# A change to a kernel

A Trainium2 kernel in Tile. Each change is traced through the code before it is run; then its result is given, and at the end why.

## The inputs

From the reference program:

~~~python
D_MODEL = 1024
BATCH = 1
SEQ = 2048
DEPTH = 1
CHUNK = 64
QBLOCK = 128
HEAD_DIM = 64
MIX_WIDTH = D_MODEL
A_HEADS = 4
A_WIDTH = A_HEADS * 2 * HEAD_DIM
B_HEADS = 8
B_WIDTH = B_HEADS * HEAD_DIM
IN_WIDTH = 6 * 512
D_FF = ((8 * D_MODEL // 3 + 255) // 256) * 256
PLE_DIM = 256
ROPE_THETA = 10000.0
LN_EPS = 1e-5
DEEPNORM_ALPHA = (2.0 * DEPTH) ** 0.25
DEEPNORM_BETA = (8.0 * DEPTH) ** -0.25
kernel_name = "hymba_diff_stickbreak_deepnorm_encoder"
_first_inputs = setup_inputs
_narrow_inputs = setup_inputs
~~~

The reference program's inputs, by name, type and shape:

~~~text
x: float32 [1, 2048, 1024]
p: float32 [1, 1, 2048, 256]
ln_emb_g: float32 [1024]
ln_emb_b: float32 [1024]
w_in: float32 [1, 1024, 3072]
lam_q1: float32 [1, 64]
lam_k1: float32 [1, 64]
lam_q2: float32 [1, 64]
lam_k2: float32 [1, 64]
subln_g: float32 [1, 128]
w_out: float32 [1, 1024, 1024]
ln1_g: float32 [1, 1024]
ln1_b: float32 [1, 1024]
w_ffn_gate: float32 [1, 1024, 2816]
w_ffn_up: float32 [1, 1024, 2816]
w_ffn_down: float32 [1, 2816, 1024]
ln2_g: float32 [1, 1024]
ln2_b: float32 [1, 1024]
w_ple_gate: float32 [1, 1024, 1024]
b_ple_gate: float32 [1, 1024]
w_ple_proj: float32 [1, 256, 1024]
ln3_g: float32 [1, 1024]
ln3_b: float32 [1, 1024]
~~~

## The kernel

This version passes the check below.

~~~python
import math
from contextlib import ExitStack
import numpy as np
import concourse.bass as bass
import concourse.tile as tile
from concourse import mybir
from concourse.masks import make_identity
F32 = mybir.dt.float32
F32R = mybir.dt.float32r
BF16 = mybir.dt.bfloat16
AF = mybir.ActivationFunctionType
ALU = mybir.AluOpType
AX = mybir.AxisListType
PSUM = bass.MemoryType.PSUM
DRAM = bass.MemoryType.DRAM
S = 2048
D = 1024
KT = D // 128
FF = 2816
NF = FF // 128
PLE = 256
TG = 512
NTG = S // TG
EPS = 1e-5
ALPHA = 2.0 ** 0.25
NEG = -1e30
LAM_INIT = 0.8 - 0.6 * math.exp(-0.3 * 0)
RS = 2.0 ** -11
PE = mybir.EngineType.PE
TAIL, GAP = 0.15, 4.0
LEADS = [(0.75, 3.0, (('b', 0, (0, 8), 1), ('a', (0, 1), (0, 4), 3), ('a', (2, 3), (0, 2), 1), ('a', (2, 3), (2, 4), 1))),
         (0.6, 3.0, (('b', 1, (0, 8), 1),)),
         (1.0, 5.0, (('a', (4, 5), (0, 4), 1), ('b', 2, (0, 4), 1))),
         (1.0, 5.0, (('b', 2, (4, 8), 1), ('a', (6, 7), (0, 4), 1))),
         (1.1, 3.0, (('b', 3, (0, 8), 1),))]
class Ring:
    def __init__(self, *pools):
        self.slots = [p for p, n in pools for _ in range(n)]
        self.sizes = dict((id(p), n) for p, n in pools)
        self.i = 0
    def tile(self, shape, dtype, name, tag):
        p = self.slots[self.i % len(self.slots)]
        self.i += 1
        return p.tile(shape, dtype, name=name, tag=tag, bufs=self.sizes[id(p)])
class Order:
    def __init__(self, tc):
        self.tc = tc
    def after(self, later, earlier):
        self.tc.add_manual_dep(later, earlier, mybir.DependencyInfo(
            mybir.DependencyClass.NoSync, mybir.DependencyReason.DATA), reason="Order")
    def traced(self, since):
        res = []
        for i in reversed(self.tc.nc.cur_bb.bb.instructions):
            if i.engine == PE:
                if i.name == since:
                    break
                res.append(i)
        return res
    def last(self):
        return next(i.name for i in reversed(self.tc.nc.cur_bb.bb.instructions) if i.engine == PE)
class Beside(Order):
    def __init__(self, tc, start, may):
        super().__init__(tc)
        self.start, self.may = start, may
        self.items, self.marks, self.kind = [], [], None
        self.end, self.pos, self.n = 0.0, 0.0, 0
    def lead(self, share, slack, items, cost=None, fresh=True):
        self.pos, self.items = self.end if fresh else min(self.pos, self.end), list(items)
        self.begin()
        self.share = share * (self.end - self.pos) / cost if cost else share
        self.pos -= self.share * slack
    def begin(self):
        while self.items and self.may(self.items[0]):
            item = self.items.pop(0)
            if item[0] != self.kind:
                self.kind = item[0]
                self.end += GAP
                if self.marks:
                    self.marks.append((self.end, self.marks[-1][1]))
            for c in self.start(*item[:3]):
                self.end += c * item[3]
                self.marks.append((self.end, self.last()))
    def fill(self, g):
        while True:
            self.begin()
            while self.n < len(self.marks) - 1 and self.marks[self.n + 1][0] <= self.pos:
                self.n += 1
            last = self.last()
            try:
                c = next(g)
            except StopIteration:
                return
            if self.marks and self.marks[self.n][0] <= self.pos:
                for i in self.traced(last):
                    self.after(i, self.marks[self.n][1])
            self.pos += self.share * c
class Tables(Order):
    def __init__(self, tc, scrap, src):
        super().__init__(tc)
        self.scrap, self.src = scrap, src
        self.func, self.gate, self.ops = None, None, []
    def run(self, func, **kw):
        act = self.tc.nc.scalar
        if func != self.func:
            g = act.activation(out=self.scrap, in_=self.src, func=func).ins
            for i in self.ops:
                self.after(g, i)
            self.func, self.gate, self.ops = func, g.name, []
        i = act.activation(func=func, **kw).ins
        self.after(i, self.gate)
        self.ops.append(i.name)
def trunk(tc, ctx, a, out):
    nc = tc.nc
    vec, act, pe, pool, sync = nc.vector, nc.scalar, nc.tensor, nc.gpsimd, nc.sync
    def f(t):
        return t.bitcast(F32)
    def pools(es, side="left"):
        return lambda n, bufs, **kw: es.enter_context(
            tc.tile_pool(name=n, bufs=bufs, reuse_waits="tile", side=side, **kw))
    const = ctx.enter_context(tc.tile_pool(name="const", bufs=1))
    dram = ctx.enter_context(tc.tile_pool(name="scratch", bufs=1, space=DRAM))
    h0_d = dram.tile([S, D], F32, name="h0_d")
    qA_d = dram.tile([8, 2, 64, S], F32, name="qA_d")
    kA_d = dram.tile([8, 2, 64, S], F32, name="kA_d")
    qB_d = dram.tile([8, 2, 64, S], F32, name="qB_d")
    kB_d = dram.tile([8, 2, 64, S], F32, name="kB_d")
    vA_d = dram.tile([S, 4, 2, 128], F32, name="vA_d")
    vB_d = dram.tile([S, 8, 2, 64], F32, name="vB_d")
    mix_d = dram.tile([KT, 128, S], F32, name="mix_d")
    hT_d = dram.tile([NTG - 1, KT, 128, 2, TG], F32, name="hT_d")
    ident = const.tile([128, 128], F32, name="ident")
    make_identity(nc, ident)
    identb = const.tile([128, 128], BF16, name="identb")
    vec.tensor_copy(identb, ident)
    maskA = const.tile([128, 64], BF16, name="maskA")
    pool.memset(maskA, 0.0)
    pool.memset(maskA[0:64], NEG)
    maskB = const.tile([128, 128], BF16, name="maskB")
    pool.memset(maskB, 0.0)
    pool.affine_select(out=maskB, in_=maskB, pattern=[[-1, 128]], base=-1, channel_multiplier=1,
                       compare_op=ALU.is_ge, fill=NEG)
    mhalf = const.tile([128, 4], F32, name="mhalf")
    pool.memset(mhalf, -0.5)
    epst = const.tile([128, 1], F32, name="epst")
    pool.memset(epst, EPS)
    ones = const.tile([128, 1], F32, name="ones")
    pool.memset(ones, 1.0)
    scrap = const.tile([128, 1], F32, name="scrap")
    pl = pools(ctx)
    rp, wpa, hp0 = pl("raw", 3), pl("wa", 5), pl("hT", 8)
    acc, gu, att, avp = (pl(n, b, space=PSUM) for n, b in (("acc", 2), ("gu", 2), ("att", 3), ("avp", 1)))
    four = Ring((acc, 2), (gu, 2))
    tables = Tables(tc, scrap, epst)
    def bank(p, shape, name):
        return p.tile(shape, F32, name=name, tag="bank")
    def mm3(ps, lh, ll, rh, rl, first, last):
        pe.matmul(ps, lh, rh, start=first, stop=False)
        pe.matmul(ps, lh, rl, start=False, stop=False)
        pe.matmul(ps, ll, rh, start=False, stop=last)
    def split(src, hi, lo, lo_eng=None, scale=None):
        if scale is None:
            act.activation(out=hi, in_=src, func=AF.Copy)
            (lo_eng or vec).tensor_tensor(out=lo, in0=src, in1=f(hi), op=ALU.subtract)
        else:
            act.activation(out=hi, in_=src, func=AF.Copy, scale=scale)
            (lo_eng or vec).scalar_tensor_tensor(out=lo, in0=src, scalar=scale, in1=f(hi),
                                                 op0=ALU.mult, op1=ALU.subtract)
    def load_gb(gp, *names):
        res = []
        for name in names:
            row = []
            for i in range(2):
                t = gp.tile([128, 512], F32, name="gb", tag="gb")
                sync.dma_start(out=t, in_=a[name][:, 512 * i:512 * i + 512].to_broadcast([128, 512]))
                row.append(t)
            res.append(row)
        return res
    hs = [slice(0, 512), slice(512, 1024)]
    def layer_norm(sp, src, dst, g, b):
        st = sp.tile([128, 2, 6], F32, name="st", tag="st")
        for j in range(2):
            vec.bn_stats(out=st[:, j], in_=src[:, hs[j]])
        mv = sp.tile([128, 2], F32, name="mv", tag="mv")
        vec.bn_aggr(out=mv, in_=st)
        rstd = sp.tile([128, 2], F32, name="rstd", tag="rstd")
        vec.tensor_scalar(out=rstd[:, 1:2], in0=mv[:, 1:2], scalar1=EPS, scalar2=None, op0=ALU.add)
        pool.tensor_tensor(out=rstd[:, 0:1], in0=rstd[:, 1:2], in1=mhalf[:, 0:1], op=ALU.pow)
        for j in range(2):
            vec.scalar_tensor_tensor(out=src[:, hs[j]], in0=src[:, hs[j]], scalar=mv[:, 0:1], in1=g[j],
                                     op0=ALU.subtract, op1=ALU.mult)
        for j in range(2):
            vec.scalar_tensor_tensor(out=dst[:, hs[j]], in0=src[:, hs[j]], scalar=rstd[:, 0:1], in1=b[j],
                                     op0=ALU.mult, op1=ALU.add)
    def to_T(hp, src_tiles, res):
        for k in range(KT):
            ps = bank(att, [128, TG], "ps")
            for j in (3, 0, 1, 2):
                pe.transpose(ps[:, 128 * j:128 * j + 128], src_tiles[j][:, 128 * k:128 * k + 128], ident)
            t = hp.tile([128, 2, TG], F32R, name="hT", tag="hT")
            split(ps, t[:, 0], t[:, 1])
            res.append(t)
            yield 0.44
    def load_w(wp, src, tag="w"):
        n = list(src.shape[1:])
        raw = rp.tile([128] + n, F32, name="raw", tag="raw")
        sync.dma_start(out=raw, in_=src)
        w = wp.tile([128, 2] + n, F32R, name="w", tag=tag)
        split(raw, w[:, 0], w[:, 1], lo_eng=pool)
        return w
    def drain(g):
        for _ in g:
            pass
    def merge(*streams):
        drain(merged(*streams))
    def merged(*streams):
        st = [[x[0], float(x[1]), 0.0, x[2] if len(x) > 2 else 0.0] for x in streams]
        while st:
            s = min(st, key=lambda s: s[3] + (1 - s[3]) * s[2] / s[1])
            try:
                cost = next(s[0])
                s[2] += cost
                yield cost
            except StopIteration:
                st.remove(s)
    def w_cols(wp, w0, n, tag="w"):
        if n == 512:
            return [load_w(wp, a["w_in"][128 * k:128 * k + 128, w0:w0 + n], tag) for k in range(KT)]
        ws = [load_w(wp, a["w_in"][256 * k:256 * k + 256, w0:w0 + n].rearrange("(r p) c -> p r c", p=128), tag)
              for k in range(KT // 2)]
        return [w[:, :, r] for w in ws for r in range(2)]
    def project(c, hT, tg, wp, op, pp, js=None, ws=None):
        c0 = tg * TG
        if c in (0, 1):
            cs = op.tile([128, 2, TG], F32, name="cs", tag="cs", bufs=1)
            sync.dma_start(out=cs[:, 0], in_=a["cos"][:, c0:c0 + TG])
            sync.dma_start(out=cs[:, 1], in_=a["sin"][:, c0:c0 + TG])
            dst = qA_d if c == 0 else kA_d
            for j in js:
                ws = ws or w_cols(wp, 512 * c + 256 * j, 256)
                ps = []
                for hf in range(2):
                    p_ = bank(pp, [128, TG], "pj")
                    m0 = 128 * hf
                    for k in range(KT):
                        mm3(p_, ws[k][:, 0, m0:m0 + 128], ws[k][:, 1, m0:m0 + 128],
                            hT[k][:, 0], hT[k][:, 1], k == 0, k == KT - 1)
                        yield 0.65
                    ps.append(p_)
                t = [op.tile([128, 2, TG], F32, name=f"rt{i}", tag="hl") for i in range(2)]
                for i in range(2):
                    vec.tensor_tensor(out=t[i][:, 0], in0=ps[i], in1=cs[:, i], op=ALU.mult)
                    vec.tensor_tensor(out=t[1 - i][:, 1], in0=ps[i], in1=cs[:, 1 - i], op=ALU.mult)
                pool.tensor_tensor(out=t[0][:, 0], in0=t[0][:, 0], in1=t[1][:, 0], op=ALU.subtract)
                pool.tensor_tensor(out=t[0][:, 1], in0=t[0][:, 1], in1=t[1][:, 1], op=ALU.add)
                for hf in range(2):
                    hl = op.tile([128, 2, TG], F32R, name="hl", tag="hl")
                    split(t[0][:, hf], hl[:, 0], hl[:, 1], scale=0.125 if c == 0 else None)
                    for s in range(2):
                        sync.dma_start(out=dst[4 * j:4 * j + 4, s, 32 * hf:32 * hf + 32, c0:c0 + TG],
                                       in_=f(hl[:, s]))
            return
        if c in (3, 4):
            dst = qB_d if c == 3 else kB_d
            for j in range(2):
                ws = w_cols(wp, 512 * c + 256 * j, 256)
                for m in range(2 * j, 2 * j + 2):
                    p_ = bank(pp, [128, TG], "pj")
                    m0 = 128 * (m % 2)
                    for k in range(KT):
                        mm3(p_, ws[k][:, 0, m0:m0 + 128], ws[k][:, 1, m0:m0 + 128],
                            hT[k][:, 0], hT[k][:, 1], k == 0, k == KT - 1)
                        yield 0.65
                    hl = op.tile([128, 2, TG], F32R, name="hl", tag="hl")
                    split(p_, hl[:, 0], hl[:, 1], scale=0.125 if c == 3 else None)
                    for s in range(2):
                        sync.dma_start(out=dst[2 * m:2 * m + 2, s, :, c0:c0 + TG], in_=f(hl[:, s]))
            return
        nh, hd, dst, n = (4, 128, vA_d, 512) if c == 2 else (4, 64, vB_d, 256)
        for i in range(512 // n):
            if n == 256:
                ws = w_cols(wp, 512 * c + n * i, n)
            for j in range(4):
                p_ = bank(pp, [128, n], "pj")
                t0 = 128 * j
                for k in range(KT):
                    mm3(p_, hT[k][:, 0, t0:t0 + 128], hT[k][:, 1, t0:t0 + 128],
                        ws[k][:, 0], ws[k][:, 1], k == 0, k == KT - 1)
                    yield 0.65 * n / 512
                hl = op.tile([128, nh, 2, hd], F32R, name="hl", tag="hl")
                split(p_.rearrange("p (h e) -> p h e", h=nh), hl[:, :, 0], hl[:, :, 1])
                sync.dma_start(out=dst[c0 + t0:c0 + t0 + 128, 4 * i:4 * i + 4], in_=f(hl))
    def stage_embed(hp, op):
        with ExitStack() as es:
            pl = pools(es, "right")
            xp, sp, gp, w1, w4 = (pl(n, b) for n, b in (("e_x", 4), ("e_s", 4), ("e_g", 4),
                                                            ("e_w", 8), ("e_w4", 4)))
            gb = []
            def load_x(tg, j):
                ht = xp.tile([128, D], F32, name="ht", tag="ht")
                r0 = tg * TG + j * 128
                sync.dma_start(out=ht, in_=a["x"][r0:r0 + 128])
                return ht
            def embed(tg, j, ht):
                layer_norm(sp, ht, ht, *gb)
                r0 = tg * TG + j * 128
                sync.dma_start(out=h0_d[r0:r0 + 128], in_=ht)
                return ht
            wres = {}
            def weights(c):
                if c not in wres:
                    wres[c] = w_cols(w1 if c == 2 else w4, 512 * c, 512 if c == 2 else 256, f"w{c}")
                return wres[c]
            def chunks(tg, hT, cs):
                for c in cs:
                    yield from project(c, hT, tg, None, op, four, (0,), weights(c))
            def spill(tg, hT):
                for k in range(KT):
                    sync.dma_start(out=hT_d[tg - 1, k], in_=f(hT[k]))
            def turn(tg, hT):
                tiles = [embed(tg, j, load_x(tg, j)) for j in range(4)]
                yield from to_T(hp, tiles, hT)
                if tg:
                    spill(tg, hT)
            def turn_first(tg, hT):
                hT.extend(hp.tile([128, 2, TG], F32R, name="hT", tag="hT") for _ in range(KT))
                xs = [load_x(tg, 0)]
                gb.extend(load_gb(gp, "ln_emb_g", "ln_emb_b"))
                for j in range(4):
                    if j + 1 < 4:
                        xs.append(load_x(tg, j + 1))
                    ht = embed(tg, j, xs[j])
                    if j == 0:
                        weights(2)
                    for i in range(2):
                        ps = bank(att, [128, 4, 128], "ps")
                        for k in range(4):
                            pe.transpose(ps[:, k], ht[:, 512 * i + 128 * k:512 * i + 128 * k + 128], ident)
                        for k in range(4):
                            t = hT[4 * i + k][:, :, 128 * j:128 * j + 128]
                            split(ps[:, k], t[:, 0], t[:, 1])
                spill(tg, hT)
            hT = []
            turn_first(NTG - 1, hT)
            for tg in range(NTG - 1, -1, -1):
                drain(chunks(tg, hT, (2,)))
                nxt = []
                if tg:
                    merge((chunks(tg, hT, (0, 1)), 20.8), (turn(tg - 1, nxt), 3.5))
                    hT = nxt
                else:
                    drain(chunks(tg, hT, (0, 1)))
            return hT
    QG = 256
    def group_a(qgs, heads, st, kp, ep, e1p, wp, sp, sc, tp):
        for h in range(*heads):
            for qg in qgs:
                box = []
                gens = [(scores_a(h, qg, box, kp, ep, e1p, sp, sc), 4 * (qg * 2 + 1.5) * 128 * 2 / 2400 + 0.2)]
                if st["sums"]:
                    gens.append(st["sums"])
                if st["tail"]:
                    gens.append((tail_a(*st["tail"], sp, tp), 1.0, TAIL))
                yield from merged(*gens)
                st["tail"], st["next"] = st["next"], []
                st["sums"] = (sums_a(h, qg, box, st["next"], kp, wp, sp, tp), (qg + 1) * 1.07, 0.25)
        if st["ends"]():
            yield from merged(st["sums"], (tail_a(*st["tail"], sp, tp), 1.0, TAIL))
            yield from tail_a(*st["next"], sp, tp)
            st.update(sums=None, tail=None, next=None)
    def scores_a(h, qg, box, kp, ep, e1p, sp, sc):
        q0 = qg * QG
        nk = [q0 + 128, q0 + 256]
        parts = range(0, nk[1], 512)
        es_, ls = {}, {}
        for m in (1, 0):
            qt = kp.tile([128, 2, QG], F32R, name="qt", tag="qt", bufs=4)
            for r in range(2):
                sync.dma_start(out=f(qt[64 * r:64 * r + 64]),
                               in_=qA_d[2 * h + m, :, :, q0:q0 + QG].rearrange("s d t -> d s t"))
            mx = []
            for t in range(2):
                es_[m, t] = [(e1p if m else ep)() for _ in range(0, nk[t], 1024)]
                mx.append(sp.tile([128, 4], F32, name="mx", tag="mx"))
            for i, k0 in enumerate(parts):
                kt = kp.tile([128, 512], F32R, name="kt", tag="kt", bufs=4)
                sync.dma_start(out=f(kt), in_=kA_d[2 * h + m, :, :, k0:k0 + 512].rearrange("s d t -> (s d) t"))
                for t in range(2):
                    w = min(512, nk[t] - k0)
                    diag = k0 + w == nk[t]
                    ps = bank(sc, [128, 512], "ps")
                    ks, qs = kt[:, :w], slice(128 * t, 128 * t + 128)
                    pe.matmul(ps[:, :w], qt[:, 0, qs], ks, start=True, stop=False)
                    pe.matmul(ps[:, :w], qt[:, 1, qs], ks, start=False, stop=not diag)
                    if diag:
                        pe.matmul(ps[:, w - 64:w], identb, maskA, start=False, stop=True)
                    e0 = k0 % 1024
                    vec.tensor_scalar(out=es_[m, t][k0 // 1024][:, e0:e0 + w], in0=ps[:, :w], scalar1=-1.0,
                                      scalar2=mx[t][:, i - 1:i] if i else 3.0e38, op0=ALU.mult, op1=ALU.min,
                                      accum_out=mx[t][:, i:i + 1])
                    yield w * 2 / 2400
            for t in range(2):
                l = sp.tile([128, 3], F32, name="l", tag="l")
                for i, e in enumerate(es_[m, t]):
                    e = e[:, :min(nk[t] - 1024 * i, 1024)]
                    tables.run(AF.Exp, out=e, in_=e, scale=-1.0, bias=mx[t][:, len(parts) - 1:len(parts)],
                               accum_out=l[:, i:i + 1])
                if len(es_[m, t]) > 1:
                    vec.tensor_tensor(out=l[:, 2:3], in0=l[:, 0:1], in1=l[:, 1:2], op=ALU.add)
                    l = l[:, 2:3]
                ls[m, t] = l[:, 0:1]
        l0s = sp.tile([128, 2], F32, name="l0s", tag="l0s")
        for t in range(2):
            r = sp.tile([128, 1], F32, name="r", tag="r")
            vec.reciprocal(out=r, in_=ls[1, t])
            vec.scalar_tensor_tensor(out=r, in0=ls[0, t], scalar=neglam, in1=r, op0=ALU.mult, op1=ALU.mult)
            vec.tensor_scalar(out=l0s[:, t:t + 1], in0=ls[0, t], scalar1=RS, scalar2=None, op0=ALU.mult)
            for i, (e0, e1) in enumerate(zip(es_[0, t], es_[1, t])):
                ks = slice(0, min(nk[t] - 1024 * i, 1024))
                vec.scalar_tensor_tensor(out=e0[:, ks], in0=e1[:, ks], scalar=r, in1=e0[:, ks],
                                         op0=ALU.mult, op1=ALU.add)
        box.extend((es_[0, 0], es_[0, 1], l0s))
    def sums_a(h, qg, box, tail, kp, wp, sp, tp):
        q0 = qg * QG
        ws, l0s = box[:2], box[2]
        av = bank(avp, [128, QG], "av")
        last = q0 // 128 + 1
        def turned(i):
            ps = bank(tp, [128, 2, QG], "pt")
            wt = wp.tile([128, 2, 2, QG], F32R, name="wt", tag="wt", bufs=2)
            for u in range(2):
                for j in range(2):
                    if i + u <= q0 // 128 + j:
                        k = i + u
                        pe.transpose(ps[:, u, 128 * j:128 * j + 128],
                                     ws[j][k // 8][:, 128 * (k % 8):128 * (k % 8) + 128], ident)
            if i + 1 < last:
                split(ps, wt[:, 0], wt[:, 1])
            else:
                split(ps[:, 0], wt[:, 0, 0], wt[:, 1, 0])
                split(ps[:, 1, 128:], wt[:, 0, 1, 128:], wt[:, 1, 1, 128:])
            return wt
        wts = [turned(0)]
        yield 0.43
        for i in range(0, last + 1, 2):
            if i % 4 == 0:
                vt = kp.tile([128, 4, 2, 128], F32R, name="vt", tag="vt", bufs=2)
                sync.dma_start(out=f(vt), in_=vA_d[128 * i:128 * i + 512, h].rearrange("(t p) s e -> p t s e", p=128))
            if i + 2 <= last:
                wts.append(turned(i + 2))
            wt = wts.pop(0)
            for u in range(2):
                c0 = 128 if i + u == last else 0
                mm3(av[:, c0:], vt[:, (i + u) % 4, 0], vt[:, (i + u) % 4, 1],
                    wt[:, 0, u, c0:], wt[:, 1, u, c0:], i + u == 0, i + u == last)
            yield 1.07 if i + 2 <= last else 0.64
        y = sp.tile([128, QG], F32, name="y", tag="y", bufs=2)
        act.activation(out=y, in_=av, func=AF.Copy)
        sq = sp.tile([128, QG], F32, name="sq", tag="sq", bufs=1)
        act.activation(out=sq, in_=av, func=AF.Square, scale=RS)
        tail.extend((h, q0, y, sq, l0s))
    def tail_a(h, q0, y, sq, l0s, sp, tp):
        ss = bank(tp, [128, 2], "ss")
        for t in range(2):
            pe.matmul(ss[:, t:t + 1], sq[:, 128 * t:128 * t + 128], ones, start=True, stop=True)
        le = sp.tile([128, 2], F32, name="le", tag="le", bufs=2)
        vec.scalar_tensor_tensor(out=le, in0=l0s, scalar=EPS, in1=l0s, op0=ALU.mult, op1=ALU.mult)
        den = sp.tile([128, 2], F32, name="den", tag="den", bufs=2)
        vec.scalar_tensor_tensor(out=den, in0=ss, scalar=1.0 / 128.0, in1=le, op0=ALU.mult, op1=ALU.add)
        rst = sp.tile([128, 2], F32, name="rst", tag="rst", bufs=2)
        pool.tensor_tensor(out=rst, in0=den, in1=mhalf[:, 0:2], op=ALU.pow)
        yield 0.5
        rb = bank(tp, [128, QG], "rb")
        for t in range(2):
            pe.transpose(rb[:, 128 * t:128 * t + 128], rst[:, t:t + 1].to_broadcast([128, 128]), ident)
        vec.scalar_tensor_tensor(out=y, in0=y, scalar=gs2, in1=rb, op0=ALU.mult, op1=ALU.mult)
        sync.dma_start(out=mix_d[h, :, q0:q0 + QG], in_=y)
        yield 0.4
    rot = [0]
    def group_b(tg, heads, ep, oms, sp, kp, wp, op, sc, tp):
        q0 = tg * TG
        blocks = [(h, c, sub) for h in range(*heads) for c in range(tg, -1, -1) for sub in range(2)]
        st = {}
        def scores(blk, u):
            h, c, sub = blk
            if sub == 0 and u == 0:
                if c == tg:
                    qt = kp.tile([128, 2, TG], F32R, name="qt", tag="qt", bufs=2)
                    for r in range(2):
                        sync.dma_start(out=f(qt[64 * r:64 * r + 64]),
                                       in_=qB_d[h, :, :, q0:q0 + TG].rearrange("s d t -> d s t"))
                    cy = sp.tile([128, 4], F32, name="cy", tag="cy") if tg else None
                    st["q"] = qt, cy
                kt = kp.tile([128, 512], F32R, name="kt", tag="kt", bufs=2)
                sync.dma_start(out=f(kt), in_=kB_d[h, :, :, 512 * c:512 * c + 512].rearrange("s d t -> (s d) t"))
                vt = kp.tile([128, 4, 2, 64], F32R, name="vt", tag="vt", bufs=3)
                sync.dma_start(out=f(vt), in_=vB_d[512 * c:512 * c + 512, h].rearrange("(t p) s e -> p t s e", p=128))
                st["k"] = kt, vt
            qt, cy = st["q"]
            kt, vt = st["k"]
            if u == 0:
                st[blk] = [], vt
            t = 2 * sub + u
            diag = c == tg
            w = 128 * (t + 1) if diag else 512
            ps = bank(sc, [128, 512], "ps")
            pe.matmul(ps[:, :w], qt[:, 0, 128 * t:128 * t + 128], kt[:, :w], start=True, stop=False)
            pe.matmul(ps[:, :w], qt[:, 1, 128 * t:128 * t + 128], kt[:, :w], start=False, stop=not diag)
            if diag:
                pe.matmul(ps[:, w - 128:w], identb, maskB, start=False, stop=True)
            om = oms[rot[0] % len(oms)]
            rot[0] += 1
            be = ep.tile([128, 512], F32, name="be", tag="be", bufs=6)
            pr = ep.tile([128, 513], F32, name="pr", tag="pr", bufs=2)
            tables.run(AF.Sigmoid, out=om[:, 512 - w:512], in_=ps[:, :w], scale=-1.0)
            tables.run(AF.Sigmoid, out=be[:, :w], in_=ps[:, :w])
            rev = om[:, 512:511 - w if w < 512 else None:-1]
            vec.tensor_tensor_scan(out=pr[:, w::-1], data0=rev, data1=rev,
                                   initial=1.0 if diag else cy[:, t:t + 1], op0=ALU.mult, op1=ALU.bypass)
            if c:
                vec.tensor_copy(out=cy[:, t:t + 1], in_=pr[:, 0:1])
            pool.tensor_tensor(out=be[:, :w], in0=be[:, :w], in1=pr[:, 1:w + 1], op=ALU.mult)
            st[blk][0].append(be)
            return w * 2 / 2400
        def turned(blk, p):
            h, c, sub = blk
            ws, vt = st[blk]
            pt = bank(tp, [128, 2, 256], "pt")
            wt = wp.tile([128, 2, 2, 256], F32R, name="wt", tag="wt")
            cut = c == tg and p == sub
            for u in range(2):
                for j in range(u if cut else 0, 2):
                    i = 2 * p + u
                    pe.transpose(pt[:, u, 128 * j:128 * j + 128], ws[j][:, 128 * i:128 * i + 128], ident)
            if cut:
                split(pt[:, 0], wt[:, 0, 0], wt[:, 1, 0])
                split(pt[:, 1, 128:], wt[:, 0, 1, 128:], wt[:, 1, 1, 128:])
            else:
                split(pt, wt[:, 0], wt[:, 1])
            return wt, cut
        def sums(blk, p, wt, cut):
            h, c, sub = blk
            vt = st[blk][1]
            if c == tg and sub == 0 and p == 0:
                st["av"] = bank(avp, [128, TG], "av")
            av = st["av"]
            for u in range(2):
                i = 2 * p + u
                c0 = 128 if cut and u else 0
                o = av[:, 256 * sub + c0:256 * sub + 256]
                vs = vt[:, i].rearrange("p s e -> p (s e)")
                pe.matmul(o, vs, wt[:, 0, u, c0:], start=c == tg and sub == 0 and i == 0, stop=False)
                pe.matmul(o, vs, wt[:, 1, u, c0:], start=False, stop=c == 0 and sub == 1 and i == pairs(blk) * 2 - 1)
        def pairs(blk):
            return blk[2] + 1 if blk[1] == tg else 2
        def finish(h):
            av = st["av"]
            y = op.tile([64, TG], F32, name="yb", tag="y")
            act.activation(out=y, in_=av[64:128], func=AF.Copy)
            vec.tensor_tensor(out=y, in0=av[0:64], in1=y, op=ALU.add)
            r0 = 64 * (h % 2)
            sync.dma_start(out=mix_d[4 + h // 2, r0:r0 + 64, q0:q0 + TG], in_=y)
        steps = [(blk, p) for blk in blocks for p in range(pairs(blk))]
        after = dict(zip(blocks, blocks[1:]))
        yield scores(blocks[0], 0)
        yield scores(blocks[0], 1)
        yield scores(blocks[1], 0)
        wt = turned(*steps[0])
        yield 0.44
        for n, (blk, p) in enumerate(steps):
            first, last = p == 0, p == pairs(blk) - 1
            nb = after.get(blk)
            if first and nb:
                yield scores(nb, 1)
            if last and nb and nb in after:
                yield scores(after[nb], 0)
            nx = turned(*steps[n + 1]) if n + 1 < len(steps) else None
            sums(blk, p, *wt)
            wt = nx
            yield 0.87
            if last and blk[1] == 0 and blk[2] == 1:
                finish(blk[0])
    def b_pools(es, name):
        pl = pools(es, "right")
        kp, ep, wp, sp, op, cp = (pl(name + n, b) for n, b in
                                  (("k", 2), ("e", 1), ("w", 2), ("s", 3), ("o", 1), ("c", 1)))
        oms = []
        for i in range(2):
            om = cp.tile([128, 513], F32, name=f"om{i}")
            pool.memset(om[:, 512:513], 1.0)
            oms.append(om)
        return lambda tg, heads, sc, tp: group_b(tg, heads, ep, oms, sp, kp, wp, op, sc, tp)
    def a_pools(es, name, n, ends, *more):
        pl = pools(es, "right")
        kp, ep, wp, sp = pl(name + "k", 2), pl(name + "e", n), pl(name + "w", 2), pl(name + "s", 6)
        turn = [0]
        def e0():
            turn[0] += 1
            p, tag = ((ep, "e"), more[0])[turn[0] % 2]
            return p.tile([128, 1024], F32, name="e0", tag=tag)
        def e1():
            return more[1][0].tile([128, 1024], F32, name="e1", tag=more[1][1])
        st = dict(sums=None, tail=None, next=None, ends=ends)
        return lambda qgs, heads, sc, tp: group_a(qgs, heads, st, kp, e0, e1, wp, sp, sc, tp)
    wps, accs = [Ring((wpa, 5))], [acc]
    def load_mix(tg):
        ts = []
        for k in range(KT):
            raw = rp.tile([128, TG], F32, name="mraw", tag="raw")
            sync.dma_start(out=raw, in_=mix_d[k, :, tg * TG:tg * TG + TG])
            t = (hx if tg and k < 4 else hp0).tile([128, 2, TG], F32R, name="mT", tag="hT")
            split(raw, t[:, 0], t[:, 1], lo_eng=pool)
            ts.append(t)
        return lambda k, j, s: ts[k][:, s, 128 * j:128 * j + 128]
    def turn_rows(src, ts):
        for i in range(2):
            ps = bank(att, [128, 4, 128], "ps")
            for k in range(4):
                pe.transpose(ps[:, k], src[:, 512 * i + 128 * k:512 * i + 128 * k + 128], ident)
            t = (hp0 if len(ts) < 4 else hx).tile([128, 2, 4, 128], F32R, name="rT", tag="hT")
            split(ps, t[:, 0], t[:, 1])
            ts.append(t)
    def rows(ts):
        return lambda k, j, s: ts[2 * j + k // 4][:, s, k % 4]
    def w_tile(name, k, fh):
        return load_w(wps[0], a[name][128 * k:128 * k + 128, hs[fh]])
    def summed(x, ws, j):
        ps = bank(accs[0], [128, 512], "acc")
        n = len(ws)
        for i, w in enumerate(ws):
            mm3(ps, x(i, j, 0), x(i, j, 1), w[:, 0], w[:, 1], i == 0, i == n - 1)
            yield 0.65
        return ps
    def wide(x, name, fh, use):
        ps = [bank(four, [128, 512], "acc") for _ in range(4)]
        for k in range(KT):
            w = w_tile(name, k, fh)
            for j in range(4):
                mm3(ps[j], x(k, j, 0), x(k, j, 1), w[:, 0], w[:, 1], k == 0, k == KT - 1)
                if k == KT - 1:
                    use(j, ps[j])
            yield 2.6
    def done(g):
        try:
            while True:
                next(g)
        except StopIteration as e:
            return e.value
    def add_to(s, ps, first):
        if first:
            vec.scalar_tensor_tensor(out=s, in0=s, scalar=ALPHA, in1=ps, op0=ALU.mult, op1=ALU.add)
        else:
            vec.tensor_tensor(out=s, in0=s, in1=ps, op=ALU.add)
    def load_h0(tg):
        ht = []
        for j in range(4):
            t = tk.tile([128, D], F32, name="tok", tag="tok")
            r0 = tg * TG + 128 * j
            sync.dma_start(out=t, in_=h0_d[r0:r0 + 128])
            ht.append(t)
        return ht
    def out_proj(ht, x):
        for fh in range(2):
            yield from wide(x, "w_out", fh, lambda j, ps: add_to(ht[j][:, hs[fh]], ps, True))
    def normed(ht, name, then):
        g, b = load_gb(gp, name + "_g", name + "_b")
        for j in range(4):
            layer_norm(sp, ht[j], ht[j], g, b)
            then(j)
    def norm1(h1, hT):
        normed(h1, "ln1", lambda j: None)
        yield from to_T(hp0, h1, hT)
    def gate_up(m, hT):
        pss = []
        for name in ("w_ffn_gate", "w_ffn_up"):
            ps = bank(gu, [128, TG], "gu")
            for kh in range(2):
                raw = w1.tile([128, 4, 128], F32, name="w1r", tag="w1r", bufs=2)
                sync.dma_start(out=raw, in_=a[name][m, :, 4 * kh:4 * kh + 4])
                w = w1.tile([128, 2, 4, 128], F32R, name="w1", tag="w1")
                split(raw, w[:, 0], w[:, 1], lo_eng=pool)
                for k in range(4):
                    kk = 4 * kh + k
                    mm3(ps, w[:, 0, k], w[:, 1, k], hT[kk][:, 0], hT[kk][:, 1], kk == 0, kk == KT - 1)
                    yield 0.65
            pss.append(ps)
        sg = op.tile([128, TG], F32, name="sg", tag="sg")
        act.activation(out=sg, in_=pss[0], func=AF.Tanh, scale=0.5)
        vec.scalar_tensor_tensor(out=sg, in0=sg, scalar=1.0, in1=pss[0], op0=ALU.add, op1=ALU.mult)
        vec.scalar_tensor_tensor(out=sg, in0=sg, scalar=0.5, in1=pss[1], op0=ALU.mult, op1=ALU.mult)
        ft = fp.tile([128, 2, TG], F32R, name="ft", tag="ft")
        split(sg, ft[:, 0], ft[:, 1])
        return ft
    def ffn(h1, hT, cuts):
        fts = {}
        end = cuts[-1]
        for m0, m1 in zip(cuts, cuts[1:]):
            for m in range(m0, min(m1 + 1, end)):
                if m not in fts:
                    fts[m] = yield from gate_up(m, hT)
            def down(ws, fh, j):
                ps = yield from summed(lambda i, j, s: fts[m0 + i][:, s, 128 * j:128 * j + 128], ws, j)
                add_to(h1[j][:, hs[fh]], ps, m0 == 0)
            if m1 < NF:
                for fh in range(2):
                    ws = [w_tile("w_ffn_down", m, fh) for m in range(m0, m1)]
                    for j in range(4):
                        yield from down(ws, fh, j)
            else:
                ws = [[w_tile("w_ffn_down", m, fh) for m in range(m0, m1)] for fh in range(2)]
                for j in range(4):
                    for fh in range(2):
                        yield from down(ws[fh], fh, j)
    def load_p(tg, tp, tag):
        ts = []
        for k in range(2):
            raw = rp.tile([128, TG], F32, name="praw", tag="raw")
            sync.dma_start(out=raw, in_=a["pT"][128 * k:128 * k + 128, tg * TG:tg * TG + TG])
            t = tp.tile([128, 2, TG], F32R, name="pT", tag=tag)
            split(raw, t[:, 0], t[:, 1], scale=0.5)
            ts.append(t)
        return lambda k, j, s: ts[k][:, s, 128 * j:128 * j + 128]
    def store(tg, ht, j):
        r0 = tg * TG + 128 * j
        sync.dma_start(out=out[r0:r0 + 128], in_=ht[j])
    def gate(g, bias, ps):
        vec.tensor_tensor(out=g, in0=bias, in1=ps, op=ALU.add)
        act.activation(out=g, in_=g, func=AF.Tanh, scale=0.5)
    def gated(h, g, e):
        vec.scalar_tensor_tensor(out=g, in0=g, scalar=1.0, in1=e, op0=ALU.add, op1=ALU.mult)
        add_to(h, g, True)
    def ple(tg, h2, x, px):
        bg, = load_gb(gp, "b_ple_gate")
        for fh in range(2):
            gt = [fp.tile([128, 2, 512], F32, name="gt", tag="ft") for _ in range(2)]
            gs = [gt[j // 2][:, j % 2] for j in range(4)]
            yield from wide(x, "w_ple_gate", fh, lambda j, ps: gate(gs[j], bg[fh], ps))
            ws = [w_tile("w_ple_proj", k, fh) for k in range(2)]
            for j in range(4):
                gated(h2[j][:, hs[fh]], gs[j], (yield from summed(px, ws, j)))
        normed(h2, "ln3", lambda j: store(tg, h2, j))
    def last(tg, h2, px, gx):
        h2T = []
        es_ = [tk.tile([128, D], F32, name="e", tag="tok") for _ in range(4)]
        for fh in range(2):
            ws = [w_tile("w_ple_proj", k, fh) for k in range(2)]
            for j in range(4):
                act.activation(out=es_[j][:, hs[fh]], in_=done(summed(px, ws, j)), func=AF.Copy)
        normed(h2, "ln2", lambda j: turn_rows(h2[j], h2T))
        bg, = load_gb(gx, "b_ple_gate")
        ws = [[w_tile("w_ple_gate", k, fh) for k in range(KT)] for fh in range(2)]
        def gates(j):
            gt = fp.tile([128, D], F32, name="gt", tag="ft")
            for fh in range(2):
                gate(gt[:, hs[fh]], bg[fh], done(summed(rows(h2T), ws[fh], j)))
                gated(h2[j][:, hs[fh]], gt[:, hs[fh]], es_[j][:, hs[fh]])
        g, b = load_gb(gp, "ln3_g", "ln3_b")
        for j in range(4):
            gates(j)
            layer_norm(sp, h2[j], h2[j], g, b)
            store(tg, h2, j)
    late, es = ExitStack(), ctx.enter_context(ExitStack())
    pl = pools(late)
    wpb, op, hpb = pl("wb", 2), pl("p_o", 4), pl("p_h", 4)
    wp = Ring((wpa, 5), (wpb, 2))
    hT = stage_embed(Ring((hp0, 8), (hpb, 4)), op)
    neglam = const.tile([128, 1], F32, name="neglam")
    gs2 = const.tile([128, 1], F32, name="gs2")
    with tc.tile_pool(name="lamp", bufs=1) as lp:
        lam = lp.tile([128, 4, 64], F32, name="lam")
        for j, n in enumerate(("lam_q1", "lam_k1", "lam_q2", "lam_k2")):
            sync.dma_start(out=lam[:, j], in_=a[n].to_broadcast([128, 64]))
        pr = lp.tile([128, 2, 64], F32, name="pr")
        vec.tensor_tensor(out=pr, in0=lam[:, 0:4:2], in1=lam[:, 1:4:2], op=ALU.mult)
        sm = lp.tile([128, 2], F32, name="sm")
        vec.tensor_reduce(out=sm, in_=pr, axis=AX.X, op=ALU.add)
        ee = lp.tile([128, 2], F32, name="ee")
        act.activation(out=ee, in_=sm, func=AF.Exp)
        vec.tensor_tensor(out=neglam, in0=ee[:, 1:2], in1=ee[:, 0:1], op=ALU.subtract)
        vec.tensor_scalar(out=neglam, in0=neglam, scalar1=-LAM_INIT, scalar2=None, op0=ALU.add)
        gcol = lp.tile([128, 1], F32, name="gcol")
        sync.dma_start(out=gcol, in_=a["subln_g"])
        vec.tensor_scalar(out=gs2, in0=gcol, scalar1=(1.0 - LAM_INIT) * RS, scalar2=None, op0=ALU.mult)
    pl = pools(es, "right")
    hx, tk, gp, sp = pl("d_h", 4), pl("d_t", 8), pl("d_g", 4), pl("d_s", 2)
    def load_hT(tg):
        res = []
        for k in range(KT):
            t = (hp0 if tg == 2 else hx if k < 4 else hpb).tile([128, 2, TG], F32R, name="hTq", tag="hT")
            sync.dma_start(out=f(t), in_=hT_d[tg - 1, k])
            res.append(t)
        return res
    ready = set()
    def units(tg, hT, cs=((0, 1), (3,), (4,), (5,)), pp=acc):
        for c in cs:
            for n in c:
                yield from project(n, hT, tg, wp, op, pp, (1,))
            ready.add((tg, c))
    drain(units(0, hT, ((3,), (4,), (5,), (0, 1)), four))
    kind, kes, use, tps = None, ExitStack(), None, gu
    def start(g, tg, heads):
        nonlocal kind, kes, use
        if g != kind:
            kes.close()
            kes, kind = ExitStack(), g
            use = a_pools(kes, "a", 3 if tps is gu else 4, lambda: not beside.items or beside.items[0][0] != "a", (tk, "tok"), (tk, "tok") if tps is gu else (hx, "hT")) if g == "a" else b_pools(kes, "b")
        return use(tg, heads, att, tps)
    def may(item):
        g, tg, heads = item[:3]
        if g == "a":
            return heads[1] <= 2 or all((qg // 2, (0, 1)) in ready for qg in tg)
        return (tg, (5,)) in ready
    def transition(tg, h2, h1, hT):
        h2T = []
        x = load_mix(tg + 1)
        h1.extend(load_h0(tg + 1))
        normed(h2, "ln2", lambda j: turn_rows(h2[j], h2T))
        yield 3.5
        yield from out_proj(h1, x)
        px = load_p(tg, fp, "ft")
        yield from norm1(h1, hT)
        yield from ple(tg, h2, rows(h2T), px)
    beside = Beside(tc, start, may)
    beside.lead(*LEADS[0])
    beside.fill(units(1, load_hT(1)))
    beside.fill(units(2, load_hT(2)))
    assert not beside.items
    tps = att
    hT3 = load_hT(3)
    x, h1, hT = load_mix(0), load_h0(0), []
    drain(out_proj(h1, x))
    drain(norm1(h1, hT))
    beside.lead(*LEADS[1], fresh=False)
    beside.fill(units(3, hT3))
    late.close()
    pl = pools(es)
    fp, w1, op = pl("d_f", 4), pl("d_w1", 4), pl("d_o", 2)
    cuts = (0, 3, 6, 9, 12, 15, 18, 20, NF)
    for tg in range(NTG - 1):
        beside.lead(*LEADS[2 + tg], cost=343.2, fresh=tg > 0)
        beside.fill(ffn(h1, hT, cuts))
        h2, h1, hT = h1, [], []
        drain(transition(tg, h2, h1, hT))
    kes.close()
    gx = pools(es, "right")("d_gx", 2)
    wps[0] = Ring((wpa, 5), (pools(es, "right")("d_wx", 11), 11))
    accs[0] = Ring((acc, 2), (att, 3))
    px = load_p(NTG - 1, hx, "hT")
    drain(ffn(h1, hT, (0, 3, 6, 9, 12, 15, 18, NF)))
    last(NTG - 1, h1, px, gx)
_ORDER = ["x", "pT", "ln_emb_g", "ln_emb_b", "w_in", "cos", "sin", "lam_q1", "lam_k1", "lam_q2", "lam_k2",
          "subln_g", "w_out", "ln1_g", "ln1_b", "w_ffn_gate", "w_ffn_up", "w_ffn_down", "ln2_g", "ln2_b",
          "w_ple_gate", "b_ple_gate", "w_ple_proj", "ln3_g", "ln3_b"]
def layout(inputs):
    i = {k: np.asarray(v) for k, v in inputs.items()}
    o = {"x": i["x"][0], "pT": i["p"][0, 0].T}
    for n in ("ln_emb_g", "ln_emb_b"):
        o[n] = i[n].reshape(1, D)
    for n in ("lam_q1", "lam_k1", "lam_q2", "lam_k2", "ln1_g", "ln1_b", "ln2_g", "ln2_b", "b_ple_gate",
              "ln3_g", "ln3_b"):
        o[n] = i[n]
    o["subln_g"] = i["subln_g"].reshape(128, 1)
    w = i["w_in"][0]
    parts = []
    for c in range(6):
        p = w[:, 512 * c:512 * c + 512]
        if c < 2:
            p = p.reshape(D, 2, 4, 2, 32).transpose(0, 1, 3, 2, 4).reshape(D, 512)
        parts.append(p)
    o["w_in"] = np.concatenate(parts, axis=1)
    inv = (np.float32(1) / (10000.0 ** (np.arange(0, 64, 2) / 64)).astype(np.float32)).astype(np.float32)
    ang = inv[:, None] * np.arange(S, dtype=np.float32)[None, :]
    o["cos"] = np.tile(np.cos(ang), (4, 1))
    o["sin"] = np.tile(np.sin(ang), (4, 1))
    for n in ("w_out", "w_ffn_down", "w_ple_gate", "w_ple_proj"):
        o[n] = i[n][0]
    for n in ("w_ffn_gate", "w_ffn_up"):
        o[n] = i[n][0].reshape(KT, 128, NF, 128).transpose(2, 1, 0, 3)
    return {k: np.ascontiguousarray(o[k]) for k in _ORDER}
def kernel(**inputs):
    import concourse.bacc as bacc
    from concourse.bass_utils import run_bass_kernel_spmd
    nc = bacc.Bacc("TRN2", target_bir_lowering=False, num_devices=1)
    lay = layout(inputs)
    arrays, aps = {}, {}
    for name, v in lay.items():
        arrays[f"in_{name}_dram"] = v
        aps[name] = nc.dram_tensor(f"in_{name}_dram", v.shape, mybir.dt.from_np(v.dtype), kind="ExternalInput").ap()
    out = nc.dram_tensor("out_0_dram", (S, D), F32, kind="ExternalOutput").ap()
    with tile.TileContext(nc, schedule_with_timeline_sim=True) as tc, ExitStack() as ctx:
        trunk(tc, ctx, aps, out)
    r = run_bass_kernel_spmd(nc, [arrays], core_ids=[0])
    return r.results[0]["out_0_dram"].reshape(1, S, D)
~~~

## The check

Each version is built for the chip and then run in the instruction-level simulator with its race detector on. The run must end, and the outputs must be finite and agree with the reference within bounds. A version can fail by a data race, a semaphore race, a deadlock, NaN or inf, wrong values, a read of memory that it has not written, or a refusal by the build. The simulator fills memory that was never written with NaN and refuses most reads of bytes that still belong to an earlier tile. Tile gives a tile its slot at its first write; tiles of one tag take their slots in the order in which the code first writes them, while other ready work may be reordered; a deadlock over slots is found when the kernel is built. The race detector takes semaphore waits and drains, with what follows from them, as order. Queue order serves between TensorE's matmuls and transposes, except in the row-tile case below; on another engine it does not order a compute instruction's write after an earlier compute instruction's read, whatever the distance. It also counts as data races, when nothing orders them, two engines on one PSUM bank and 32-partition quadrant, reads included; two matmuls from different row tiles of one tiling mode into one bank and quadrant; and two Pool instructions in which different Q7 cores both read or both write the same 16 partitions, the cores being counted from each operand's start partition. A wait on an engine's compute instruction covers its earlier compute instructions. Most reads of SBUF or PSUM bytes last written under another tensor's name are refused, padding included.

## Change 1, to the kernel above

~~~diff
--- before.py
+++ after.py
@@ -27,7 +27,7 @@
 LAM_INIT = 0.8 - 0.6 * math.exp(-0.3 * 0)
 RS = 2.0 ** -11
 PE = mybir.EngineType.PE
-TAIL, GAP = 0.15, 4.0
+KEEP, QD, TAIL, GAP = 3, 0, 0.15, 4.0
 LEADS = [(0.75, 3.0, (('b', 0, (0, 8), 1), ('a', (0, 1), (0, 4), 3), ('a', (2, 3), (0, 2), 1), ('a', (2, 3), (2, 4), 1))),
          (0.6, 3.0, (('b', 1, (0, 8), 1),)),
          (1.0, 5.0, (('a', (4, 5), (0, 4), 1), ('b', 2, (0, 4), 1))),
@@ -352,38 +352,58 @@
             return hT
     QG = 256
     def group_a(qgs, heads, st, kp, ep, e1p, wp, sp, sc, tp):
+        kept = st["kept"]
+        def keep(what, load):
+            if qgs[-1] > KEEP:
+                return load()
+            if what not in kept:
+                kept[what] = load()
+            return kept[what]
         for h in range(*heads):
             for qg in qgs:
                 box = []
-                gens = [(scores_a(h, qg, box, kp, ep, e1p, sp, sc), 4 * (qg * 2 + 1.5) * 128 * 2 / 2400 + 0.2)]
+                gens = [(scores_a(h, qg, box, kp, ep, e1p, sp, sc, keep), 4 * (qg * 2 + 1.5) * 128 * 2 / 2400 + 0.2)]
                 if st["sums"]:
                     gens.append(st["sums"])
                 if st["tail"]:
                     gens.append((tail_a(*st["tail"], sp, tp), 1.0, TAIL))
                 yield from merged(*gens)
                 st["tail"], st["next"] = st["next"], []
-                st["sums"] = (sums_a(h, qg, box, st["next"], kp, wp, sp, tp), (qg + 1) * 1.07, 0.25)
+                st["sums"] = (sums_a(h, qg, box, st["next"], kp, wp, sp, tp, keep), (qg + 1) * 1.07, 0.25)
         if st["ends"]():
             yield from merged(st["sums"], (tail_a(*st["tail"], sp, tp), 1.0, TAIL))
             yield from tail_a(*st["next"], sp, tp)
             st.update(sums=None, tail=None, next=None)
-    def scores_a(h, qg, box, kp, ep, e1p, sp, sc):
+    def key_tile(kp, h, m, k0):
+        kt = kp.tile([128, 512], F32R, name="kt", tag="kt", bufs=4)
+        sync.dma_start(out=f(kt), in_=kA_d[2 * h + m, :, :, k0:k0 + 512].rearrange("s d t -> (s d) t"))
+        return kt
+    def value_tile(kp, h, i):
+        vt = kp.tile([128, 4, 2, 128], F32R, name="vt", tag="vt", bufs=2)
+        sync.dma_start(out=f(vt), in_=vA_d[128 * i:128 * i + 512, h].rearrange("(t p) s e -> p t s e", p=128))
+        return vt
+    def query_tile(kp, src, n):
+        qt = kp.tile([128, 2, n], F32R, name="qt", tag="qt", bufs=4 if n == QG else 2)
+        if QD:
+            src = src.rearrange("s d t -> d s t")
+            sync.dma_start(out=f(qt).rearrange("(r d) s t -> r d s t", r=2), in_=src.unsqueeze(0).to_broadcast([2, 64, 2, n]))
+        else:
+          for r in range(2):
+            sync.dma_start(out=f(qt[64 * r:64 * r + 64]), in_=src.rearrange("s d t -> d s t"))
+        return qt
+    def scores_a(h, qg, box, kp, ep, e1p, sp, sc, keep):
         q0 = qg * QG
         nk = [q0 + 128, q0 + 256]
         parts = range(0, nk[1], 512)
         es_, ls = {}, {}
         for m in (1, 0):
-            qt = kp.tile([128, 2, QG], F32R, name="qt", tag="qt", bufs=4)
-            for r in range(2):
-                sync.dma_start(out=f(qt[64 * r:64 * r + 64]),
-                               in_=qA_d[2 * h + m, :, :, q0:q0 + QG].rearrange("s d t -> d s t"))
+            qt = query_tile(kp, qA_d[2 * h + m, :, :, q0:q0 + QG], QG)
             mx = []
             for t in range(2):
                 es_[m, t] = [(e1p if m else ep)() for _ in range(0, nk[t], 1024)]
                 mx.append(sp.tile([128, 4], F32, name="mx", tag="mx"))
             for i, k0 in enumerate(parts):
-                kt = kp.tile([128, 512], F32R, name="kt", tag="kt", bufs=4)
-                sync.dma_start(out=f(kt), in_=kA_d[2 * h + m, :, :, k0:k0 + 512].rearrange("s d t -> (s d) t"))
+                kt = keep(("k", h, m, k0), lambda: key_tile(kp, h, m, k0))
                 for t in range(2):
                     w = min(512, nk[t] - k0)
                     diag = k0 + w == nk[t]
@@ -419,7 +439,7 @@
                 vec.scalar_tensor_tensor(out=e0[:, ks], in0=e1[:, ks], scalar=r, in1=e0[:, ks],
                                          op0=ALU.mult, op1=ALU.add)
         box.extend((es_[0, 0], es_[0, 1], l0s))
-    def sums_a(h, qg, box, tail, kp, wp, sp, tp):
+    def sums_a(h, qg, box, tail, kp, wp, sp, tp, keep):
         q0 = qg * QG
         ws, l0s = box[:2], box[2]
         av = bank(avp, [128, QG], "av")
@@ -443,8 +463,7 @@
         yield 0.43
         for i in range(0, last + 1, 2):
             if i % 4 == 0:
-                vt = kp.tile([128, 4, 2, 128], F32R, name="vt", tag="vt", bufs=2)
-                sync.dma_start(out=f(vt), in_=vA_d[128 * i:128 * i + 512, h].rearrange("(t p) s e -> p t s e", p=128))
+                vt = keep(("v", h, i), lambda: value_tile(kp, h, i))
             if i + 2 <= last:
                 wts.append(turned(i + 2))
             wt = wts.pop(0)
@@ -484,10 +503,7 @@
             h, c, sub = blk
             if sub == 0 and u == 0:
                 if c == tg:
-                    qt = kp.tile([128, 2, TG], F32R, name="qt", tag="qt", bufs=2)
-                    for r in range(2):
-                        sync.dma_start(out=f(qt[64 * r:64 * r + 64]),
-                                       in_=qB_d[h, :, :, q0:q0 + TG].rearrange("s d t -> d s t"))
+                    qt = query_tile(kp, qB_d[h, :, :, q0:q0 + TG], TG)
                     cy = sp.tile([128, 4], F32, name="cy", tag="cy") if tg else None
                     st["q"] = qt, cy
                 kt = kp.tile([128, 512], F32R, name="kt", tag="kt", bufs=2)
@@ -599,7 +615,7 @@
             return p.tile([128, 1024], F32, name="e0", tag=tag)
         def e1():
             return more[1][0].tile([128, 1024], F32, name="e1", tag=more[1][1])
-        st = dict(sums=None, tail=None, next=None, ends=ends)
+        st = dict(kept={}, sums=None, tail=None, next=None, ends=ends)
         return lambda qgs, heads, sc, tp: group_a(qgs, heads, st, kp, e0, e1, wp, sp, sc, tp)
     wps, accs = [Ring((wpa, 5))], [acc]
     def load_mix(tg):
~~~

### Trace

1. Hunks in order.
 - Constants: adds `KEEP = 3`, `QD = 0`; `TAIL` and `GAP` keep their values.
 - `group_a`: takes `kept = st["kept"]` and defines `keep(what, load)`, handed to `scores_a` and `sums_a`.
 - New helpers `key_tile` (tag `kt`, 4 bufs), `value_tile` (tag `vt`, 2 bufs), `query_tile` (tag `qt`, 4 or 2 bufs).
 - `scores_a`: `qt` through `query_tile`; `kt` through `keep(("k", h, m, k0), ...)`.
 - `sums_a`: `vt` through `keep(("v", h, i), ...)`.
 - `group_b`: `qt` through `query_tile`, 512 columns.
 - `a_pools`: `st` gains `kept={}`.

2. Constants and `query_tile`. With `QD = 0` the `if QD:` branch with `unsqueeze` is never traced. The `else` branch has its `for` at ten spaces and its body at twelve, which is legal Python. It issues the two DMAs of 64 partitions as before: `qt[0:64]` and `qt[64:128]`, both from `src.rearrange("s d t -> d s t")`. For A, `n = 256 = QG` gives `bufs=4`; for B, `n = 512` gives `bufs=2`. Shapes and counts equal the removed lines, so nothing changes in `qt`, in either group.

3. Helpers. `key_tile` and `value_tile` are defined in `trunk` before any generator runs. The lambdas capture `k0` and `i`, but `load()` is called inside `keep` at once, so a late binding cannot change the index. Each DMA source is the same slice as the removed one. Any fresh load is therefore right; only reuse remains open.

4. How long does `kept` live? It is made once per `a_pools` call. `start` calls `a_pools` only under `if g != kind:`. `LEADS[0]` has items `('b', 0, (0, 8), 1)`, `('a', (0, 1), (0, 4), 3)`, `('a', (2, 3), (0, 2), 1)`, `('a', (2, 3), (2, 4), 1)`. After B, `kind` becomes `"a"` at the first A item and stays so for the two that follow. All three A items share one `st`, one `kept` and one `kp`.
 `qgs[-1]` is 1, 3 and 3 there, so `if qgs[-1] > KEEP` is false every time and every load goes through the dictionary. In the later leads `qgs[-1]` is 5 or 7, so those load afresh; no stale key crosses into them.

5. First trips, item `(0, 1), (0, 4)`. `h = 0`, `qg = 0`: `nk[1] = 256`, `parts = range(0, 256, 512)` gives `k0 = 0`. `m = 1` loads kt#1 under `("k",0,1,0)`, `m = 0` loads kt#2. `qg = 1`: `nk[1] = 512`, `k0 = 0` again, both found in `kept`. `h = 1` loads kt#3 and kt#4. All four `kt` slots are now taken.
 `h = 2` misses under `("k",2,1,0)` and calls `key_tile`: kt#5, the fifth tile on a tag of four. `h = 3` makes kt#7 and kt#8.

6. Question: are kt#1 to kt#4 finished when kt#5 needs a slot? Item `(2, 3), (0, 2)` runs `h = 0, 1` with `qg = 2, 3`. At `h = 0, qg = 2`: `nk[1] = 768`, `parts` gives `k0 = 0, 512`. The lookup `("k", 0, 1, 0)` hits and returns kt#1, and `m = 0` returns kt#2. At `h = 1` the lookups return kt#3 and kt#4. So `pe.matmul(ps[:, :w], qt[:, 0, qs], ks, ...)` of a later item reads each of the four tiles. A tile is released only after all its accessors, so none of the four slots frees before those later matmuls, whichever slot kt#5 would take.

7. Can the later matmuls be moved ahead so the slots free? The `h = 0, qg = 2` matmul writes `ps = bank(sc, [128, 512], "ps")`, with `sc` being `att`, tag `bank`, 3 slots. Tiles of one tag are first written in code order. The `h = 2, qg = 0` `ps` tiles of the same tag come earlier in the code, and the first of them is first written by the matmul reading kt#5.
 The chain is: kt#5's DMA waits for the release of one of kt#1 to kt#4; that release waits for a matmul of `qg = 2` or above in the third item; that matmul's `ps` comes after the `h = 2` `ps` in the tag order; the `h = 2` matmul waits for kt#5's DMA. The cycle closes with no other slot to take.

8. Does `may` delay things so that the reuse never appears? For the second item both qgs give `qg // 2 = 0`, and `(0, (0, 1))` was added by `drain(units(0, ...))`. For the third, `heads[1] <= 2` is true at once. Both are emitted in the first `begin`, in item order, heads 0 to 3 before the `(2, 3)` item. Nothing splits the pools between them.

9. `vt`, the same question with 2 bufs. `sums_a` at `h = 0, i = 0` keeps vt#1 and at `h = 1` vt#2; `h = 2` needs vt#3. In the third item `h = 0, qg = 2` has `last = 5`, so `i = 0` hits vt#1, and `h = 1` hits vt#2. Both slots are held by later reads. `av` comes from `avp`, one slot, tag `bank`, written in code order, so the `h = 2` `av` must come before the `h = 0, qg = 2` one. This is a second, independent cycle.

10. Fourth item, `(2, 4)`: it looks up `("k",2,1,0)` and the like, again tiles from the second item. The new `k0 = 512` tiles of the third item would contend with them too. This is the same fault further on.

11. Could stale bytes be read instead, giving wrong values? That would need a slot to be handed over before the last accessor. Here the slot is not handed over while a reader is still traced, so the build meets the unsatisfiable wait before any simulated read.

12. Weighing: the fetch helpers are sound and the B path is unaltered. The cache outlives the four `kt` and two `vt` slots, and the reuse order across items crosses the slot order. Both cycles hold on every schedule, and the `kt` one is met first in the code. The forecast is a slot deadlock, found when the kernel is built.

Verdict before the run: it deadlocks (chance of passing: 4 in 100).

### Result

The version deadlocked.

~~~text
DeadlockException: Deadlock detected!
Tile gb_15108 (needed by I-15109, InstDMACopy from kernel.py::174) is waiting for a slot of tag 'gb' (without tag= or offset=, a tile's tag is its name) of pool 'd_g' (bufs=4); all of that tag's slots are held by gb_7235, gb_7237, gb_7239, gb_7241.
Tile kt_3732 (needed by I-3733, InstDMACopy from kernel.py::379) is waiting for a slot of tag 'kt' (without tag= or offset=, a tile's tag is its name) of pool 'ak' (bufs=4); all of that tag's slots are held by kt_3405, kt_3429, kt_3538, kt_3579.
Tile vt_3882 (needed by I-3883, InstDMACopy from kernel.py::383) is waiting for a slot of tag 'vt' (without tag= or offset=, a tile's tag is its name) of pool 'ak' (bufs=2); all of that tag's slots are held by vt_3499, vt_3688.
Tile qt_3919 (needed by I-3920, InstDMACopy from kernel.py::392) is waiting for a slot of tag 'qt' (without tag= or offset=, a tile's tag is its name) of pool 'ak' (bufs=4); all of that tag's slots are held by qt_3725, qt_3766, qt_3830, qt_3870.
Tile cs_8846 (needed by I-8847, InstDMACopy from kernel.py::235) is waiting for a slot of tag 'cs' (without tag= or offset=, a tile's tag is its name) of pool 'p_o' (bufs=1); all of that tag's slots are held by cs_6200.
Tile w_6373 (needed by I-6374, InstActivation from kernel.py::162) is waiting for a slot of tag 'w' (without tag= or offset=, a tile's tag is its name) of pool 'wb' (bufs=2); all of that tag's slots are held by w_6210, w_6308.
Tile raw_6386 (needed by I-6387, InstDMACopy from kernel.py::206) is waiting for a slot of tag 'raw' (without tag= or offset=, a tile's tag is its name) of pool 'raw' (bufs=3); all of that tag's slots are held by raw_6371, raw_6376, raw_6381.
Tile w_6378 (needed by I-6379, InstActivation from kernel.py::162) is waiting for a slot of tag 'w' (without tag= or offset=, a tile's tag is its name) of pool 'wa' (bufs=5); all of that tag's slots are held by w_6215, w_6220, w_6293, w_6298, w_6303.
[cut]
~~~

## Trying a fix

Steps 5 to 7 and 9 found it: `kt_3732` waits while `kt_3405`, `kt_3429`, `kt_3538`, `kt_3579` keep pool `ak`'s four slots; `vt_3882` waits behind `vt_3499`, `vt_3688`. The repair must end `kept` entries when their kind moves to another head, since only `keep` serves both tags.

~~~diff
--- before.py
+++ after.py
@@ -358,4 +358,6 @@
                 return load()
             if what not in kept:
+                for old in [x for x in kept if x[0] == what[0] and x[1] != what[1]]:
+                    del kept[old]
                 kept[what] = load()
             return kept[what]
~~~

A head of qgs 2 and 3 needs two key parts for each of two `m`, four `kt`, and `vt` at `i` 0 and 4, two. Both counts fit exactly. Keys and values are dropped separately, as `sums_a` lags one group. Every replaced tile then has its last reader earlier in the code. Pool sizes stay unchanged; the remaining risks are a slot cycle from having no spare buffer or a fault hidden by the first deadlock. Chance of passing: 90 in 100.

The patched version passed the check.

The pass confirms that the cross-item slot cycle is gone. The patch cures it, keeping reuse across the qgs of one head and giving up reuse from `(0, 1)` to `(2, 3)`. "must end `kept` entries when their kind moves to another head" is too strong: an entry never looked up again holds no slot, so ending reuse at the item suffices. The `QD` branch stays untraced, and the patched version was not run on a chip.

## Why change 1 failed

Tile frees a slot only after all accessors of its tile, and tiles of one tag are first written in code order. A cached tile is therefore safe when its last reader comes before any tile that needs its slot. A later reader is fatal when it holds the slot and cannot be scheduled ahead of that tile's use; here the order of `ps` on tag `bank` prevents that for `kt`, and the order of `av` does so for `vt`. Before the change, each trip of `scores_a` and `sums_a` made its own `kt` and `vt`, with every reader inside that trip, so no later item could hold a slot.

On a chip. The build stops while the instructions are being ordered, so no program exists and nothing reaches a chip.

The trace in hindsight. The forecast was right, and by the real cause. Steps 5 to 7 decided it, and they hold: `range(0, 768, 512)` gives two key offsets, and `last` is 5 at `qg = 2`, as steps 6 and 9 say.

The result agrees with step 9 as far as it shows a `vt` tile waiting on two held slots. No run shows that the `vt` cycle alone would stop the build. The patched version has neither cycle, nor the reuse across items that step 10 names: the third item asks for head 0 after head 3, and the fourth for head 2 after head 1, so each starts with fresh tiles. No step rested on left-out lines.

To carry over. When a change caches loaded tiles under a key, count the tiles whose last reader lies in a later loop against the tag's `bufs`, and check whether that reader comes, in code order, after a tile that still needs a slot. If it does, look for what keeps the reader from being scheduled first, such as an output tile whose tag is written in code order.
